# A change to a kernel

A Trainium2 kernel in Tile. Each change is traced through the code before it is run; then its result is given, and at the end why.

## The inputs

From the reference program:

~~~python
D_MODEL = 1024
BATCH = 1
SEQ = 512
DEPTH = 2
DEC_BATCH = 1
DEC_SEQ = 64
PAST_LEN = 1024
CHUNK = 64
EPS = 1e-6
GLA_HEADS = 4
GLA_KEY_DIM = D_MODEL // 2
GLA_VALUE_DIM = D_MODEL
GLA_DK = GLA_KEY_DIM // GLA_HEADS
GLA_DV = GLA_VALUE_DIM // GLA_HEADS
GLA_GATE_RANK = 16
GLA_GATE_NORM = 16.0
SSD_INNER = 2 * D_MODEL
SSD_HEADDIM = 64
SSD_HEADS = SSD_INNER // SSD_HEADDIM
SSD_GROUPS = 4
SSD_DSTATE = 128
CONV_WIDTH = 4
SSD_CONV_DIM = SSD_INNER + 2 * SSD_GROUPS * SSD_DSTATE
N_BRANCH = 2
IN_SPLITS = (GLA_KEY_DIM, GLA_KEY_DIM, GLA_VALUE_DIM, GLA_VALUE_DIM, GLA_GATE_RANK,
             SSD_INNER, SSD_CONV_DIM, SSD_HEADS, N_BRANCH * D_MODEL)
D_IN_PROJ = sum(IN_SPLITS)
PEER_HEADS = 8
PEER_NKEYS = 128
PEER_EXPERTS = PEER_NKEYS * PEER_NKEYS
PEER_DQ = 256
PEER_TOPK = 16
PEER_TOKEN_BLOCK = 128
kernel_name = "hybrid_gla_ssd_peer_streaming_step"
~~~

The reference program's inputs, by name, type and shape:

~~~text
x_prompt: float32 [1, 512, 1024]
x_sample: float32 [1, 64, 1024]
state_gla: float32 [2, 1, 4, 128, 256]
state_ssd: float32 [2, 1, 32, 64, 128]
state_conv: float32 [2, 1, 3, 3072]
c_prompt: float32 [1, 1024]
c_sample: float32 [1, 1024]
w_ada: float32 [2, 1024, 6144]
b_ada: float32 [2, 6144]
norm1_w: float32 [2, 1024]
w_in: float32 [2, 1024, 10288]
gla_gk_w2: float32 [2, 16, 512]
gla_gk_b: float32 [2, 512]
gla_norm_w: float32 [2, 256]
gla_proj: float32 [2, 1024, 1024]
ssd_conv_w: float32 [2, 4, 3072]
ssd_conv_b: float32 [2, 3072]
ssd_dt_bias: float32 [2, 32]
ssd_A_log: float32 [2, 32]
ssd_D: float32 [2, 32]
ssd_norm_w: float32 [2, 2048]
ssd_proj: float32 [2, 2048, 1024]
w_out: float32 [2, 1024, 1024]
norm2_w: float32 [2, 1024]
peer_wq: float32 [2, 1024, 2048]
peer_keys1: float32 [2, 8, 128, 128]
peer_keys2: float32 [2, 8, 128, 128]
peer_u: float32 [2, 16384, 1024]
peer_v: float32 [2, 16384, 1024]
final_norm_w: float32 [1024]
~~~

## The kernel

This version passes the check below. Parts that the changes do not touch are left out, as marked.

~~~python
import math
from contextlib import ExitStack
import concourse.bass as bass
import concourse.tile as tile
from concourse import mybir
from concourse._compat import with_exitstack
F32 = mybir.dt.float32
F32R = mybir.dt.float32r
I32 = mybir.dt.int32
U32 = mybir.dt.uint32
AF = mybir.ActivationFunctionType
ALU = mybir.AluOpType
PSUM = bass.MemoryType.PSUM
DRAM = bass.MemoryType.DRAM
P = 128
L = 2
D = 1024
KB = 8
NS = 64
NP = 512
T = NS + NP
HT = T // 2
EPS = 1e-6
TILES = [(0, NS)] + [(NS + P * i, P) for i in range(NP // P)]
NBLK = 128
EB = 128
GT = 128
TD = T - GT
QTILES = [(TD, GT)] + [(P * i, min(P, TD - P * i)) for i in range((TD + P - 1) // P)]
TG = 64
NG = TD // TG
SB = 2
NB1 = 62
GC = 0.5
G0 = 4
# ... lines 36 to 41 stand in the diff
               ("gnw", 2), ("snw", 16), ("Dc", 16), ("prev", 72), ("fw", 8)):
    SM[_n] = (_off, _off + _w)
    _off += _w
NSM = _off
class Weights:
    def __init__(self, nc, raw, parts, raw_bufs, lead):
        self.nc, self.raw, self.parts = nc, raw, parts
        self.items, self.rt, self.sp = [], {}, {}
        self.nd = self.ns = 0
# ... lines 51 to 56 stand in the diff
    def add(self, aps, pool=None, tag="w"):
        for a in aps:
            self.items.append((a, pool or self.parts, tag))
        return len(self.items) - len(aps)
# ... lines 61 to 67 stand in the diff
    def _split(self, i):
        a, pool, tag = self.items[i]
        pool = pool if pool is self.parts else pool[0]
        w = a.shape[-1]
        r = self.rt.pop(i)
        hi = pool.tile([P, w], F32R, name=f"{tag}hi{i}", tag=tag + "hi")
        lo = pool.tile([P, w], F32R, name=f"{tag}lo{i}", tag=tag + "lo")
        self.nc.scalar.activation(hi, r, AF.Copy)
        self.nc.gpsimd.tensor_tensor(lo, r, hi.bitcast(F32), op=ALU.subtract)
        self.sp[i] = (hi, lo)
    def advance(self, upto):
        while self.ns < min(upto, self.stop, len(self.items)):
            while self.nd <= self.ns:
                self._load(self.nd)
# ... lines 82 to 93 stand in the diff
        for s in st:
            s[2] += s[1]
            while s[3] and s[2] >= 1.0:
                s[2] -= 1.0
                s[3] = next(s[0], None) is not None
    if drain:
        for s in st:
            for _ in s[0]:
                pass
def pace(main, side):
    a = b = 0.0
    for t in main:
        a += t
        while b <= a:
            t = next(side, None)
            if t is None:
                return
            b += t
    for _ in side:
        pass
# ... lines 114 to 117 left out
def hybrid_kernel(ctx, tc, A, O):
    nc = tc.nc
    PE, DV, AC, PO = nc.tensor, nc.vector, nc.scalar, nc.gpsimd
# ... lines 121 to 124 left out
    rawp = pool("rawp", 3)
    wp = pool("wp", 2)
# ... lines 127 to 129 left out
    def ppt(name):
        return pp.tile([P, 2, 512], F32, name=name, tag="pp")
    def pat(name):
        return pa.tile([P, 512], F32, name=name, tag="pa")
    def halves(ap):
        return ap.rearrange("p (a b) -> p a b", a=2)
    iod = cst.tile([P, P], F32, name="iod")
    PO.iota(iod, pattern=[[1, P]], base=0, channel_multiplier=-1, allow_small_or_imprecise_dtypes=True)
    iota = cst.tile([P, P], F32, name="iota")
    PO.iota(iota, pattern=[[1, P]], base=0, channel_multiplier=0, allow_small_or_imprecise_dtypes=True)
# ... lines 140 to 150 left out
    DV.tensor_reduce(sel, ident.rearrange("p (g c) -> p c g", g=4)[:, 0:2, :], axis=mybir.AxisListType.X,
                     op=ALU.add)
    xs_dram = dram.tile([P, KB, T], F32, name="xs_dram")
    g_dram = [dram.tile([NG, P, P, TG], F32, name=f"g_dram{l}") for l in range(L)]
    a_dram = [dram.tile([NB1, P, TD], F32, name=f"a_dram{l}") for l in range(L)]
    W = Weights(nc, rawp, wp, 3, 1)
    def rstd_of(tp, sums, n, eps, name, tags=("rs_v", "rs_r"), bufs=1):
        v = tp.tile([P, T], F32, name=name + "v", tag=tags[0], bufs=bufs)
        for c, ps in sums:
            DV.tensor_scalar(v[:, c], ps, 1.0 / n, eps, op0=ALU.mult, op1=ALU.add)
        r = tp.tile([P, T], F32, name=name + "r", tag=tags[1], bufs=bufs)
# ... lines 162 to 164 left out
        DV.scalar_tensor_tensor(r, v, 1.5, r, op0=ALU.add, op1=ALU.mult)
        return r
    H2 = [slice(0, HT), slice(HT, T)]
    class SumSq:
        def __init__(self, tp, nb, name, tag="sq", bufs=2):
            self.tp, self.nb, self.name, self.tag, self.bufs = tp, nb, name, tag, bufs
            self.ps = [pat(f"{name}{a}") for a in range(2)]
            self.i, self.pend = 0, None
        def square(self, blk):
            sq = self.tp.tile([P, T], F32, name=f"{self.name}q{self.i}", tag=self.tag, bufs=self.bufs)
            AC.activation(sq, blk, AF.Square)
            self.pend = sq
        def more(self, blk):
            sq = self.tp.tile([P, T], F32, name=f"{self.name}m{self.i}", tag=self.tag, bufs=self.bufs)
            AC.activation(sq, blk, AF.Square)
            PO.tensor_add(self.pend, self.pend, sq)
        def mm(self):
            if self.pend is None:
                return
            for a in range(2):
                PE.matmul(self.ps[a][:, :HT], ones, self.pend[:, H2[a]], start=self.i == 0, stop=self.i == self.nb - 1)
            self.i += 1
            self.pend = None
        def sums(self):
# ... lines 189 to 195 stand in the diff
        def scale(k):
            if k < KB:
                t_ = tp.tile([P, T], F32, name=f"{name}t{k}", tag=tags[0], bufs=nb)
                (PO if k % 3 == 1 else DV).tensor_mul(t_, x[:, k, :], r)
                ts[k] = t_
        for k in range(nb - 1):
            scale(k)
        for k in range(KB):
            t_ = ts.pop(k)
            f = (fp or tp).tile([P, T], F32, name=f"{name}f{k}", tag=tags[1], bufs=2)
            for s, c in STR:
                AC.activation(f[:, c], t_[:, c], AF.Identity, scale=sc[:, k, s:s + 1], bias=sh[:, k, s:s + 1])
# ... lines 208 to 216 stand in the diff
        return sm[l][:, a:b]
    def cond_setup():
        c = cst.tile([P, KB, 2], F32, name="adac")
        nc.scalar.dma_start(c, A["cT"].rearrange("p (k s) -> p k s", s=2))
        for l in range(L):
            s_ = cst.tile([P, NSM], F32, name=f"sm{l}")
            nc.scalar.dma_start(s_, A["small"][l])
            sm.append(s_)
            mods.append(cst.tile([P, 48, 2], F32, name=f"mod{l}"))
        th = cst.tile([P, KB, 2], F32, name="adath")
        AC.activation(th, c, AF.Tanh, scale=0.5)
        DV.tensor_scalar(th, th, 0.5, 0.5, op0=ALU.mult, op1=ALU.add)
        cp = cst.tile([P, KB, 32], F32, name="adacp")
        DV.memset(cp, 0.0)
        DV.tensor_mul(cp[:, :, 0:2], th, c)
        silc.append(cp)
        for l in range(L):
            for n in ("convw", "convb", "gnw"):
                DV.tensor_scalar(smc(l, n), smc(l, n), 0.5, None, op0=ALU.mult)
    def ada_gen(tp, l, chunks, bufs):
# ... lines 237 to 239 left out
        def load(i):
            if i < len(todo):
                n, kh = todo[i]
                w = tp.tile([P, 4, 512], F32, name=f"adaw{l}_{n}_{kh}", tag="adaw", bufs=bufs)
                nc.sync.dma_start(w, A["w_ada"][l, n, :, 4 * kh:4 * kh + 4, :])
# ... lines 245 to 248 left out
        for i, (n, kh) in enumerate(todo):
            if kh == 0:
                ps = pat(f"adaps{l}_{n}")
            load(i + bufs - 1)
            w = wt_.pop(i)
            for g in range(4):
                PE.matmul(ps[32 * g:32 * g + 32, :], cp[:, 4 * kh + g, :], w[:, g, :], start=kh == 0,
# ... lines 256 to 259 left out
            r = tp.tile([P, 512], F32, name=f"adar{l}_{n}", tag="adar", bufs=1)
            AC.activation(r, ps, AF.Copy)
            yield 1
            mp = pat(f"adamp{l}_{n}")
            for j in range(4):
                PE.matmul(mp[:, 2 * j:2 * j + 2], r[:, j * P:(j + 1) * P], sel, start=True, stop=True)
            b = slice(4 * n, 4 * n + 4)
            DV.tensor_tensor(m[:, b, :], mp[:, :8].rearrange("p (b s) -> p b s", s=2),
                             smc(l, "b_ada")[:, b].unsqueeze(2).to_broadcast([P, 4, 2]), op=ALU.add)
            for c0, nm in ((2, "n1w"), (8, "n2w")):
                if n in (c0, c0 + 1):
                    o = 4 * (n - c0)
                    DV.scalar_tensor_tensor(m[:, b, :], m[:, b, :], 1.0,
                                            smc(l, nm)[:, o:o + 4].unsqueeze(2).to_broadcast([P, 4, 2]),
                                            op0=ALU.add, op1=ALU.mult)
            if n in (4, 5):
                DV.tensor_scalar(m[:, b, :], m[:, b, :], 0.5, None, op0=ALU.mult)
            yield 1
    def mixer(l, x, r):
# ... lines 279 to 291 stand in the diff
                x = tp.tile([P, KB, T], F32, name=f"x{l}")
                for k in range(KB):
                    nc.sync.dma_start(x[:, k, :], A["xT"][:, k, :])
                ss = SumSq(tp, KB, "x0s")
                for k in range(KB):
                    ss.square(x[:, k, :])
                    ss.mm()
# ... lines 299 to 305 stand in the diff
            xh, xl = src or (hh, hl)
            hi, lo = nxt()
            ps = ppt(f"pj{l}_{cur[0]}")
            for k in range(nk):
                ws = slice(k * mcols, (k + 1) * mcols)
                for j, (w, xx) in enumerate(((hi, xh), (hi, xl), (lo, xh))):
                    for a in range(2):
                        PE.matmul(ps[:mcols, a, :HT], w[:, ws], xx[:, k, H2[a]],
                                  start=k == 0 and j == 0, stop=k == nk - 1 and j == 2)
                if k % 2 == 1 and k < nk - 1:
                    yield 1
            evac(ps)
            yield 1
        mst = ExitStack()
        bg = mst.enter_context(tc.tile_pool(name=f"bg{l}", bufs=1))
        def big(name, slot):
            return bg.tile([P, KB, T], F32, name=f"{name}{l}", tag=f"big{slot}")
        pfp = mst.enter_context(tc.tile_pool(name=f"pf{l}", bufs=2))
        sst = ExitStack()
        sg = sst.enter_context(tc.tile_pool(name=f"sg{l}", bufs=1))
        wk = sst.enter_context(tc.tile_pool(name=f"wk{l}", bufs=2))
        qk = big("qk", 0)
# ... lines 328 to 334 left out
        o_ = slice(32, 64)
        gl = dts[0:16, 1, :]
        xx, de, du, dl = (dts[o_, i, :] for i in range(4))
        dcol = sg.tile([64, 2], F32, name="dcol")
        na = sg.tile([64, 1], F32, name="na")
        gw = sg.tile([16, 512], F32, name="gw", tag="Ss")
        nc.scalar.dma_start(dcol[o_, :], A["dtA"][l])
        nc.scalar.dma_start(gw, A["gkw"][l])
        rst = wk.tile([P, T], F32, name="rst", tag="ext")
        DV.memset(rst, 1.0)
        for c0, n in TILES:
            DV.memset(rst[:, c0:c0 + 1], 0.0)
        att_sb = []
        for i in range(2):
            t_ = sg.tile([P, 4, P], F32, name=f"att{i}")
# ... lines 350 to 357 stand in the diff
            yield 1
            for h in range(4):
                pg = [pat(f"pg{l}_{h}_{a}") for a in range(2)]
                for a in range(2):
                    PE.matmul(pg[a][:, :HT], gw[:, h * P:(h + 1) * P], gl[:, H2[a]], start=True, stop=True)
                    DV.tensor_scalar(u[h][:, H2[a]], pg[a][:, :HT], gkb[:, h:h + 1], -1.0, op0=ALU.add, op1=ALU.mult)
                DV.scalar_tensor_tensor(e[h], u[h], -1.0, u[h], op0=ALU.mult, op1=ALU.max)
                yield 1
            DV.scalar_tensor_tensor(de, xx, -1.0, xx, op0=ALU.mult, op1=ALU.max)
            AC.activation(de, de, AF.Exp, scale=-1.0)
            for h in range(4):
                AC.activation(e[h], e[h], AF.Exp, scale=-1.0)
            AC.activation(na[o_], dcol[o_, 1:2], AF.Exp)
            DV.tensor_scalar(na[o_], na[o_], -1.0, None, op0=ALU.mult)
            DV.tensor_scalar(du, de, 1.0, None, op0=ALU.add)
            yield 1
            AC.activation(dl, du, AF.Ln)
            for h in range(4):
                AC.activation(e[h], e[h], AF.Ln, bias=1.0)
# ... lines 377 to 383 left out
            DV.scalar_tensor_tensor(xx, xx, 0.0, dl, op0=ALU.max, op1=ALU.add)
            DV.tensor_scalar(dl, xx, na[o_], None, op0=ALU.mult)
            yield 1
            for h in range(4):
                DV.scalar_tensor_tensor(u[h], u[h], 0.0, e[h], op0=ALU.max, op1=ALU.add)
                DV.tensor_tensor_scan(bp[:, h, :], rst, u[h], 0.0, op0=ALU.mult, op1=ALU.add)
                yield 1
            for t, (c0, n) in enumerate(TILES):
                pt = pat(f"dtp{l}_{t}")
                PE.transpose(pt[:n, 0:32], xx[:, c0:c0 + n], ident[o_, 32:64])
                PE.transpose(pt[:n, 32:64], dl[:, c0:c0 + n], ident[o_, 32:64])
# ... lines 395 to 397 left out
            for t, (c0, n) in enumerate(TILES):
                pt = pat(f"dtq{l}_{t}")
                PE.matmul(pt[:n, 0:32], ugt[:n, :n], datok[:n, t, :], start=True, stop=True)
                PE.matmul(pt[:, 32:64], ones[:n, :], datok[:n, t, :], start=True, stop=True)
# ... lines 402 to 405 left out
        vt = big("v", 1)[:, 0:8, :].rearrange("p k t -> p (k t)")[:, 0:4 * D].rearrange("p (t c) -> p t c", t=4)
        vs = sg.tile([NS, D], F32, name="vs", tag="Ss")
# ... lines 408 to 410 left out
        def v_evac(ps, b):
            f = pfp.tile([P, T], F32, name=f"vf{b}", tag="pf")
            AC.activation(halves(f), ps[:, :, :HT], AF.Copy)
            pend.append((b, f))
        def v_tr():
            while pend:
                b, f = pend.pop()
                pt, pu = pat(f"vp{l}_{b}"), pat(f"vu{l}_{b}")
                PE.transpose(pu[:NS, :P], f[:, 0:NS], ident)
                for t in range(4):
                    c0 = TILES[t + 1][0]
                    PE.transpose(pt[:, t * P:(t + 1) * P], f[:, c0:c0 + P], ident)
# ... lines 423 to 429 stand in the diff
                for i, _ in enumerate(proj(lambda ps: v_evac(ps, b))):
                    if i == 1:
                        v_tr()
                    yield 1
        cvo = sg.tile([P, 24, 2, 3], F32, name="cvo")
        def conv(ps, cb, dst):
            w, bb, pv = smc(l, "convw"), smc(l, "convb"), smc(l, "prev")
# ... lines 437 to 439 left out
            AC.activation(ext[:, 3:NS + 3], ps[:, 0, 0:NS], AF.Copy)
            AC.activation(ext[:, NS + 6:HT + 6], ps[:, 0, NS:HT], AF.Copy)
            AC.activation(ext[:, HT + 6:T + 6], ps[:, 1, :HT], AF.Copy)
# ... lines 443 to 447 left out
            def tap(i):
                if i == 0:
                    DV.tensor_scalar(c, ext[:, 0:N], w[:, 4 * cb:4 * cb + 1], bb[:, cb:cb + 1],
                                     op0=ALU.mult, op1=ALU.add)
                else:
                    DV.scalar_tensor_tensor(c, ext[:, i:i + N], w[:, 4 * cb + i:4 * cb + i + 1], c,
                                            op0=ALU.mult, op1=ALU.add)
# ... lines 455 to 457 left out
            def fin():
                DV.scalar_tensor_tensor(dst[:, 0:NS], th[:, 0:NS], 1.0, c[:, 0:NS], op0=ALU.add, op1=ALU.mult)
                DV.scalar_tensor_tensor(dst[:, NS:T], th[:, NS + 3:N], 1.0, c[:, NS + 3:N], op0=ALU.add, op1=ALU.mult)
            cq.extend([lambda: (tap(0), tap(1)), lambda: tap(2), act, fin])
        cq = []
        def conv_gen(hf, xs, bc):
            for i in range(12):
                cb = (16 + 2 * hf + i) if i < 2 else (20 + 2 * hf + i - 2) if i < 4 else 8 * hf + i - 4
                dst = bc[:, i, :] if i < 4 else xs[:, i - 4, :]
                it = proj(lambda ps: conv(ps, cb, dst))
                while True:
                    if cq:
                        cq.pop(0)()
                    if next(it, None) is None:
                        break
                    yield 1
            while cq:
                cq.pop(0)()
        def gla_gen():
            S = sg.tile([P, 4, 256], F32, name="Sg")
            nc.scalar.dma_start(S, A["sgla"][l])
            pr = {}
            def prep(t):
                c0, n = TILES[t]
                cs = slice(c0, c0 + n)
# ... lines 483 to 486 left out
                def ex(src, sc, j):
                    e = wk.tile([P, 4, P], F32, name=f"ge{t}_{j}", tag="wt")[:, :, :n]
                    AC.activation(e, src, AF.Exp, scale=sc)
# ... lines 490 to 561 left out
        def ssd_gen(hf, xs, bc):
# ... lines 563 to 599 left out
            for t, (c0, n) in enumerate(TILES):
# ... lines 601 to 625 left out
                def inter(g):
# ... lines 627 to 629 left out
                    pe = pat(f"pe{l}{hf}_{t}_{g}").rearrange("p (b i) -> p b i", b=4)
                    yt = pat(f"yt{l}{hf}_{t}_{g}").rearrange("p (b i) -> p b i", b=4)
                    for b in range(4):
                        PE.matmul(yt[:, b, :n], S[:, 8 * g + 2 * b:8 * g + 2 * b + 2, :].rearrange("p h e -> p (h e)"),
                                  bc[:, 2 + g, cs], start=True, stop=True)
                    for b in range(4):
                        PE.matmul(pe[:, b, :n], ab[:n, 2 * b:2 * b + 2, :].rearrange("p h e -> p (h e)"),
# ... lines 637 to 642 left out
                def y_out(g, yi, yy):
                    if yy is not None:
                        DV.tensor_add(yy[:, :, :n], yy[:, :, :n], yi[:, :, :n])
                        yi = yy
                    for b in range(4):
                        xb = xs[:, 4 * g + b, cs]
                        c = 8 * hf + 4 * g + b
                        DV.scalar_tensor_tensor(xb, xb, Dc[:, c:c + 1], yi[:, b, :n], op0=ALU.mult, op1=ALU.add)
                def state(g):
                    ds = pat(f"sds{l}{hf}_{t}_{g}").rearrange("p (h e) -> p h e", h=8)
                    PE.matmul(ds.rearrange("p h e -> p (h e)"), bt[:n, g, :],
# ... lines 654 to 662 left out
                for g in range(2):
# ... lines 664 to 670 left out
                    yi = pat(f"yi{l}{hf}_{t}_{g}").rearrange("p (b i) -> p b i", b=4)
# ... lines 672 to 678 left out
                    yield 1
                if t == 0 or t == 4:
                    nc.sync.dma_start(O["ssd"][l, 0 if t == 0 else 1, hf], S)
        def gate_evac(ps, y, b):
            th = pfp.tile([P, T], F32, name=f"gth{cur[0]}", tag="pf")
            AC.activation(halves(th), ps[:, :, :HT], AF.Tanh, scale=0.5)
            DV.scalar_tensor_tensor(halves(th), halves(th), 1.0, ps[:, :, :HT], op0=ALU.add, op1=ALU.mult)
            DV.tensor_mul(y[:, b, :], y[:, b, :], th)
# ... lines 687 to 694 stand in the diff
        xs0 = big("xs0_", 2)
        weave(conv_gen(0, xs0, bc0), (gla_gen(), 11 / 46))
        bc1 = sg.tile([P, 4, T], F32, name="bc1", tag="small9_0")
        xs1 = big("xs1_", 1)
        weave(conv_gen(1, xs1, bc1), (ssd_gen(0, xs0, bc0), 31 / 46), (gla_norm(), 12 / 40))
        weave(chain(gate_gen(qk), gate_gen(xs0)), (ssd_gen(1, xs1, bc1), 31 / 62))
        nc.sync.dma_start(O["conv"][l], cvo.rearrange("p a b c -> p (a b c)"))
        sst.close()
        mg = mst.enter_context(tc.tile_pool(name=f"mg{l}", bufs=1))
        def parts(name):
            return (mg.tile([P, KB, T], F32R, name=name + "hi", tag="phi"),
                    mg.tile([P, KB, T], F32R, name=name + "lo", tag="plo"))
        def split(dst, y, b):
            AC.activation(dst[0][:, b, :], y, AF.Copy)
# ... lines 709 to 713 left out
        def norm_gen(xs, hf):
            for g in range(2):
                ss = SumSq(mg, 1, f"sn{l}_{hf}{g}", "ssq")
# ... lines 717 to 719 left out
                r = rstd_of(mg, ss.sums(), 512.0, 4 * EPS, f"sr{hf}{g}")
# ... lines 721 to 726 left out
        oT = parts("oT")
        weave(gate_gen(xs1), (chain(split_gen(oT, qk), norm_gen(xs0, 0)), 22 / 31))
        def sig_gen(src, out):
            for b in range(8):
                th = [None]
                def ev(ps):
                    th[0] = pfp.tile([P, T], F32, name=f"sg{cur[0]}", tag="pf")
                    AC.activation(halves(th[0]), ps[:, :, :HT], AF.Tanh, scale=0.5)
                yield from proj(ev)
                yield from proj(lambda ps: out(b, th[0], ps), src)
        mm = big("m", 0)
        def out_a(b, th, ps):
            DV.scalar_tensor_tensor(halves(mm[:, b, :]), halves(th), 1.0, ps[:, :, :HT], op0=ALU.add, op1=ALU.mult)
        ex = []
        if l == 0:
            ex = [(chain(ada_gen(mg, 0, range(4, 12), 3), ada_gen(mg, 1, range(12), 3)), 82 / 158)]
        side = ex
        weave(sig_gen(oT, out_a), (norm_gen(xs1, 1), 14 / 50), *side, drain=False)
        y0 = parts("y0T")
        for _ in split_gen(y0, xs0):
            pass
        brb = big("brb", 2)
        def sp_gen():
            for b in range(8):
                yield from proj(lambda ps: AC.activation(halves(brb[:, b, :]), ps[:, :, :HT], AF.Copy), y0)
        weave(sp_gen(), *side, drain=False)
        y1 = parts("y1T")
        for _ in split_gen(y1, xs1):
            pass
        x = big("xr", 1)
        nc.sync.dma_start(x, xsrc)
        def out_b(b, th, ps):
            DV.tensor_tensor(halves(brb[:, b, :]), halves(brb[:, b, :]), ps[:, :, :HT], op=ALU.add)
            DV.scalar_tensor_tensor(brb[:, b, :], th, 1.0, brb[:, b, :], op0=ALU.add, op1=ALU.mult)
            DV.tensor_add(mm[:, b, :], mm[:, b, :], brb[:, b, :])
        weave(sig_gen(y1, out_b), *side)
        mT = parts("mT")
        for _ in split_gen(mT, mm):
            pass
        ss = SumSq(mg, KB, f"n2s{l}", "ssq")
        def x_out(ps, b):
            for a, c, s in ((0, slice(0, NS), 0), (0, slice(NS, HT), 1), (1, slice(HT, T), 1)):
                pc = slice(c.start - a * HT, c.stop - a * HT)
                DV.scalar_tensor_tensor(x[:, b, c], ps[:, a, pc], ga1[:, b, s:s + 1], x[:, b, c],
                                        op0=ALU.mult, op1=ALU.add)
            ss.mm()
            ss.square(x[:, b, :])
        for b in range(8):
# ... lines 775 to 780 stand in the diff
            PE.transpose(hps[k // 4][:, (k % 4) * P:(k % 4 + 1) * P], f[:, TD:T], ident)
# ... lines 782 to 791 stand in the diff
        ub, vb = {}, {}
        AH = NB1
        for i in range(AH):
            ub[i] = W.add([A["uT"][l, i]])
        un = AH
        for sb in range(EB // SB):
            for i in range(SB * sb, SB * sb + SB):
                vb[i] = W.add([A["v"][l, i]], vpl, "v")
            if SB * sb >= NB1 - 2 * SB:
                for i in range(un, min(un + SB, EB)):
# ... lines 802 to 807 stand in the diff
        gidx = hp.tile([P, P], I32, name=f"gidx{l}", tag="gidx")
        gw = hp.tile([P, P], F32, name=f"gw{l}", tag="gw")
        agp = [up, 3]
        ag = {}
        def u_gen(b):
            hi, lo = W.get(ub[b])
            ps = pat(f"u{l}_{b}")
            for k in range(KB):
                ws = slice(k * P, (k + 1) * P)
                for j, (w, x) in enumerate(((hi, hh), (hi, hl), (lo, hh))):
                    PE.matmul(ps[:, :TD], w[:, ws], x[:, k, :TD], start=k == 0 and j == 0, stop=k == KB - 1 and j == 2)
                if k % 2 == 1 and k < KB - 1:
# ... lines 820 to 827 left out
        def gather_u():
            for j in range(P):
                g = gp.tile([P, D], F32, name=f"gu{j}", tag="g")
                PO.indirect_dma_start(out=g, out_offset=None, in_=A["u"],
# ... lines 832 to 839 left out
        def dot(j):
            g = gts.pop(j)
            DV.scalar_tensor_tensor(g, g, 1.0, h2t, op0=ALU.mult, op1=ALU.mult, accum_out=act[:, j:j + 1])
        def gather_v():
            AC.activation(act, act, AF.Gelu)
            DV.tensor_mul(gw, gw, act)
            for j in range(P):
                g = gp.tile([P, D], F32, name=f"gv{j}", tag="g")
                PO.indirect_dma_start(out=g, out_offset=None, in_=A["v"].rearrange("l b e d -> (l b e) d"),
# ... lines 849 to 856 left out
            for i in range(2):
                ps = pat(f"gt{l}_{i}")
                for b in range(4):
                    PE.transpose(ps[:, b * P:(b + 1) * P], gacc[:, (4 * i + b) * P:(4 * i + b + 1) * P], ident)
                AC.activation(acc[:, 4 * i:4 * i + 4, TD:T], ps.rearrange("p (b t) -> p b t", b=4), AF.Copy)
            yield 1
        def vadd(j):
            g = gts.pop(j)
            if j == 0:
                DV.tensor_scalar(gacc, g, gw[:, 0:1], None, op0=ALU.mult)
            else:
                DV.scalar_tensor_tensor(gacc, g, gw[:, j:j + 1], gacc, op0=ALU.mult, op1=ALU.add)
        st = ExitStack()
        t1 = st.enter_context(tc.tile_pool(name=f"pk{l}", bufs=1))
        keys = t1.tile([P, 16, P], F32, name="keys")
        nc.scalar.dma_start(keys, A["keys"][l])
        NQ = len(QTILES)
        s = t1.tile([P, NQ, 16, P], F32, name="s")
        v = t1.tile([P, NQ, 16, 16], F32, name="tv")
        ix = t1.tile([P, NQ, 16, 16], U32, name="tix")
        ixf = t1.tile([P, NQ, 8, 2, 16], F32, name="tixf")
        for ti, (c0, n) in enumerate(QTILES):
            if n < P:
                PO.memset(v[n:, ti], 0.0)
                PO.memset(ixf[n:, ti], 0.0)
# ... lines 882 to 888 stand in the diff
                b, qT = sc_q.pop(0)
                for t0 in range(0, NQ, 4):
                    ps = pat(f"sc{l}_{b}_{t0}")
                    for ti in range(t0, min(t0 + 4, NQ)):
                        c0, n = QTILES[ti]
                        PE.matmul(ps[:n, (ti - t0) * P:(ti - t0 + 1) * P], qT[:, c0:c0 + n], keys[:, b, :],
                                  start=True, stop=True)
                    n = min(QTILES[ti][1] for ti in range(t0, min(t0 + 4, NQ)))
                    w = min(4, NQ - t0)
                    AC.activation(s[:n, t0:t0 + w, b, :], ps[:n, :w * P].rearrange("p (t k) -> p t k", t=w), AF.Copy)
                tk_q.append(b)
        def top1():
            while tk_q:
                b = tk_q.pop(0)
                for ti, (c0, n) in enumerate(QTILES):
                    sb_ = s[:n, ti, b, :]
                    for j in range(2):
                        js = slice(8 * j, 8 * j + 8)
                        DV.max(v[:n, ti, b, js], sb_)
                        DV.max_index(ix[:n, ti, b, js], v[:n, ti, b, js], sb_)
# ... lines 909 to 922 stand in the diff
                        top1()
                wq_evac(ps, b)
        wq_gen()
        def top2_gen():
            yield 2.5
            scores()
            yield 2.5
# ... lines 930 to 933 left out
            for ti, (c0, n) in enumerate(QTILES):
# ... lines 935 to 939 left out
            for eng, dst, src in ((DV, cand, vv), (DV, cid, xv)):
                dst = dst.rearrange("p t h c -> p (t h) c")
                o = 0
                for a, w in enumerate(LENS):
                    eng.tensor_tensor(dst[:, :, o:o + w], src[:, :, 0, a:a + 1].to_broadcast([P, R, w]),
                                      src[:, :, 1, 0:w], op=ALU.add)
                    o += w
                eng.tensor_tensor(dst[:, :, o:o + 8], src[:, :, 0, 8:16],
                                  src[:, :, 1, 0:1].to_broadcast([P, R, 8]), op=ALU.add)
            yield 6
            for ti, (c0, n) in enumerate(QTILES):
                sc = t1.tile([P, 8, 16], F32, name=f"tsc{ti}", tag="tsc", bufs=2)
                px = t1.tile([P, 8, 16], U32, name=f"tpx{ti}", tag="tpx")
                pf = t1.tile([P, 8, 16], F32, name=f"tpf{ti}", tag="tpf", bufs=2)
                eid = t1.tile([P, 8, 16], F32, name=f"teid{ti}", tag="teid", bufs=3)
                for h in range(8):
                    cd = cand[:n, ti, h, :]
                    for j in range(2):
                        js = slice(8 * j, 8 * j + 8)
                        DV.max(sc[:n, h, js], cd)
                        DV.max_index(px[:n, h, js], sc[:n, h, js], cd)
                        if j == 0:
                            DV.match_replace(cd, sc[:n, h, js], cd, -3.0e38)
                DV.tensor_copy(pf[:n], px[:n])
                yield 9.0
                eqs = {}
                for h in range(8 + 3):
                    if h < 8:
                        eq = t1.tile([P, 16, NC_], F32, name=f"teq{ti}_{h}", tag="teq", bufs=4)
                        DV.tensor_tensor(eq[:n], pf[:n, h, :].unsqueeze(2).to_broadcast([n, 16, NC_]),
# ... lines 970 to 975 left out
                    if h >= 3:
                        DV.tensor_reduce(eid[:n, h - 3, :], eqs.pop(h - 3)[:n], axis=mybir.AxisListType.X, op=ALU.add)
# ... lines 978 to 980 left out
                DV.tensor_tensor(g, sc[:n], sc[:n, :, 0:1].to_broadcast([n, 8, 16]), op=ALU.subtract)
                if lag:
                    lag.pop(0)()
# ... lines 984 to 991 left out
        def tail(ti, c0, n, g, tr, eid):
# ... lines 993 to 1008 left out
            def tp():
# ... lines 1010 to 1013 left out
            late.append(tp)
        gst = ExitStack()
        gtp = [None]
        def g_gen():
# ... lines 1018 to 1020 left out
            def finish(p):
                stg, q, oa, ob, gi = p
                ps = pat(f"gb{l}_{gi}_{q}").rearrange("p (t i) -> p t i", t=4)
                for j in range(4):
                    PE.matmul(ps[:, j, :], ob[:, j, :], oa[:, j, :], start=True, stop=True)
                AC.activation(stg[:, :, 4 * q:4 * q + 4].rearrange("p i t -> p t i"), ps, AF.Copy)
                if q == TG // 4 - 1:
                    nc.scalar.dma_start(g_dram[l][gi], stg)
            for gi in range(NG):
                stg = gt.tile([P, P, TG], F32, name=f"stg{gi}", tag="stg", bufs=2)
                for q in range(TG // 4):
# ... lines 1032 to 1037 left out
                    elif q % 4 == 2:
                        for j in range(4):
                            AC.activation(oa[:, j, :], iota, AF.Abs, scale=-1.0, bias=sT[:, 0, t0 + j:t0 + j + 1])
                        AC.activation(oa, oa, AF.Relu, scale=-1.0, bias=1.0)
# ... lines 1042 to 1048 left out
                    pend.append((stg, q, oa, ob, gi))
                    if len(pend) > 3:
                        finish(pend.pop(0))
# ... lines 1052 to 1063 left out
        for _ in uit:
            pass
        gst.close()
        pst.close()
        accp = ExitStack()
        acx = accp.enter_context(tc.tile_pool(name=f"acx{l}", bufs=1))
        acc = acx.tile([P, KB, T], F32, name=f"acc{l}")
        dst_ = ExitStack()
        dp = dst_.enter_context(tc.tile_pool(name=f"dp{l}", bufs=1))
        gp = dst_.enter_context(tc.tile_pool(name=f"gp{l}", bufs=5))
        act = dp.tile([P, P], F32, name="act")
# ... lines 1075 to 1081 stand in the diff
        def load_g(sb):
            if sb < NSB:
                t_ = dp.tile([P, NG, SB * TG], F32, name=f"gt{sb}", tag="gt", bufs=3)
                nc.sync.dma_start(
                    t_, g_dram[l].rearrange("g p i t -> p g i t")[:, :, sb * SB:(sb + 1) * SB, :]
                    .rearrange("p g i t -> p g (i t)"))
                gtile[sb] = t_
# ... lines 1089 to 1093 left out
        ws = {}
        wpend = []
        def weights_of(sb):
            if sb >= NSB:
                return
            gs = gtile.pop(sb)
            for i in range(SB):
                b = sb * SB + i
                a = ag.pop(b)
# ... lines 1103 to 1107 left out
                AC.activation(wh, w, AF.Copy)
                wpend.append((b, w, wh, wl))
        def weights_lo():
            while wpend:
                b, w, wh, wl = wpend.pop(0)
                DV.tensor_tensor(wl, w, wh.bitcast(F32), op=ALU.subtract)
                ws[b] = (wh, wl)
        def v_gen():
# ... lines 1116 to 1120 left out
            for sb in range(NSB):
                load_g(sb + 2)
                vs_ = [W.get(vb[sb * SB + i]) for i in range(SB)]
# ... lines 1124 to 1128 left out
                for dq in range(KB // 2):
                    ps = ppt(f"vo{l}_{sb}_{dq}")
                    for a in range(2):
                        ds_ = slice((2 * dq + a) * P, (2 * dq + a + 1) * P)
                        for i in range(SB):
                            vh, vl = vs_[i]
                            wh, wl = ws[sb * SB + i]
                            for j, (vv_, ww) in enumerate(((vh, wh), (vh, wl), (vl, wh))):
                                PE.matmul(ps[:, a, :TD], vv_[:, ds_], ww,
# ... lines 1138 to 1141 left out
                    else:
                        DV.tensor_tensor(d2, d2, ps[:, :, :TD], op=ALU.add)
# ... lines 1144 to 1151 left out
                    if us and dq % 2 == 1:
                        yield from us.pop(0)
                for i in range(SB):
                    ws.pop(sb * SB + i)
        ga2 = m[:, 40:48, :]
        sq_ = []
        def combine(dq):
            if not sq_:
                sq_.append(SumSq(dp, KB, f"xo{l}", "wf"))
            for b in (2 * dq, 2 * dq + 1):
                for s_, c in STR:
                    DV.scalar_tensor_tensor(acc[:, b, c], acc[:, b, c], ga2[:, b, s_:s_ + 1], xb[b][:, c],
                                            op0=ALU.mult, op1=ALU.add)
# ... lines 1165 to 1167 left out
        def load_x(dq):
            for b in (2 * dq, 2 * dq + 1):
                t_ = dp.tile([P, T], F32, name=f"xb{b}", tag="ag", bufs=3 * SB)
                nc.sync.dma_start(t_, xs_dram[:, b, :])
                xb[b] = t_
        nsteps = 4 * NSB + 4 * (EB - AH)
        weave(v_gen(), (chain(gather_u(), gather_v()), 262 / (nsteps - 40)))
        ss = sq_[0]
        if l + 1 < L:
            nc.sync.dma_start(xs_dram, acc)
        r = rstd_of(acx, ss.sums(), D, EPS, f"xr{l}")
        W.widen(None)
        dst_.close()
# ... lines 1181 to 1191 stand in the diff
    ctx_x[0].close()
def _lay(i):
    import numpy as np
    f = lambda a: np.ascontiguousarray(np.asarray(a, dtype=np.float32))
    g = {k: np.asarray(v) for k, v in i.items()}
    def blocks(w):
        n = w.shape[1] // P
        return w.reshape(w.shape[0] // P, P, n, P).transpose(2, 1, 0, 3).reshape(n, P, -1)
    def col(w):
        return w.reshape(-1, P).T
    A = {}
    x = np.concatenate([g["x_sample"][0], g["x_prompt"][0]], 0)
    A["xT"] = x.T.reshape(KB, P, T).transpose(1, 0, 2)
    c = np.concatenate([g["c_sample"], g["c_prompt"]], 0)
    A["cT"] = c.T.reshape(KB, P, 2).transpose(1, 0, 2).reshape(P, KB * 2)
    A["w_ada"] = g["w_ada"].reshape(L, KB, P, 12, 512).transpose(0, 3, 2, 1, 4)
    small, wblk, wgd = [], [], []
    for l in range(L):
        w = g["w_in"][l]
        o = np.cumsum([0, 512, 512, 1024, 1024, 16, 2048, 3072, 32, 2048])
        q, k, v, go, gl, z, xbc, dt, gt = [w[:, o[j]:o[j + 1]] for j in range(9)]
        gd = np.concatenate([gl, np.zeros((D, 16), w.dtype), dt], 1)
        wgd.append(gd.reshape(KB, P, 64).transpose(1, 0, 2).reshape(P, KB * 64))
        bx = blocks(xbc)
        bz, bg, bt = blocks(z), blocks(go), blocks(gt)
        gp, sp0, sp1 = blocks(g["gla_proj"][l]), blocks(g["ssd_proj"][l][:1024]), blocks(g["ssd_proj"][l][1024:])
        h0 = [16, 17, 20, 21] + list(range(8))
        h1 = [18, 19, 22, 23] + list(range(8, 16))
        seq = [blocks(q), blocks(k), blocks(v), bx[h0], bx[h1], bg, bz[:8], bz[8:],
               np.stack([bt[:8], gp], 1).reshape(16, P, -1), sp0,
               np.stack([bt[8:], sp1], 1).reshape(16, P, -1), blocks(g["w_out"][l]), blocks(g["peer_wq"][l])]
        wblk.append(np.concatenate(seq, 0))
# ... lines 1224 to 1226 left out
        small.append(np.concatenate([
# ... lines 1228 to 1230 left out
    A["small"] = np.stack(small)
    A["wblk"] = np.stack(wblk)
    A["wgd"] = np.stack(wgd)
    A["gkw"] = g["gla_gk_w2"]
    A["dtA"] = np.stack([g["ssd_dt_bias"], g["ssd_A_log"]], -1)
    A["sgla"] = g["state_gla"][:, 0].transpose(0, 2, 1, 3).reshape(L, P, 4, 256)
    A["sssd"] = g["state_ssd"][:, 0].transpose(0, 3, 1, 2).reshape(L, P, 2, 16, 64).transpose(0, 2, 1, 3, 4)
    A["keys"] = np.stack([g["peer_keys1"], g["peer_keys2"]], 2).transpose(0, 4, 1, 2, 3).reshape(L, P, 16, P)
    A["uT"] = g["peer_u"].reshape(L, EB, P, KB, P).transpose(0, 1, 4, 3, 2).reshape(L, EB, P, KB * P)
    A["u"] = g["peer_u"].reshape(L * EB * P, D)
    A["v"] = g["peer_v"].reshape(L, EB, P, D)
    return {k: f(v) for k, v in A.items()}
_OUTS = {"y": (P, KB, T), "gla": (L, 2, P, 4, 256), "ssd": (L, 2, 2, P, 16, 64), "conv": (L, P, 144)}
def _unlay(r):
    import numpy as np
    y = np.asarray(r["y"]).transpose(1, 0, 2).reshape(D, T).T
    gla = np.asarray(r["gla"]).transpose(0, 1, 3, 2, 4)
    ssd = np.asarray(r["ssd"]).transpose(0, 1, 2, 4, 5, 3).reshape(L, 2, 32, 64, P)
    cv = np.asarray(r["conv"]).reshape(L, P, 24, 2, 3).transpose(0, 3, 4, 2, 1).reshape(L, 2, 3, 3072)
# ... lines 1250 to 1253 left out
def _build(shapes):
    import concourse.bacc as bacc
    nc = bacc.Bacc("TRN2", target_bir_lowering=False, num_devices=1)
    A = {k: nc.dram_tensor("in_" + k, s, F32, kind="ExternalInput").ap() for k, s in shapes.items()}
# ... lines 1258 to 1261 left out
def kernel(**inputs):
    from concourse.bass_utils import run_bass_kernel_spmd as run
    A = _lay(inputs)
# ... lines 1265 to 1267 left out
~~~

## The check

Each version is built for the chip and then run in the instruction-level simulator with its race detector on. The run must end, and the outputs must be finite and agree with the reference within bounds. A version can fail by a data race, a semaphore race, a deadlock, NaN or inf, wrong values, a read of memory that it has not written, or a refusal by the build. The simulator fills memory that was never written with NaN and refuses most reads of bytes that still belong to an earlier tile. Tile gives a tile its slot at its first write; tiles of one tag take their slots in the order in which the code first writes them, while other ready work may be reordered; a deadlock over slots is found when the kernel is built.

## Change 1, to the kernel above

~~~diff
--- before.py
+++ after.py
@@ -36,6 +36,7 @@
 TL = 3.0
 LENS = [16, 8, 5, 4, 3, 2, 2, 2]
 NC_ = 50
+NF1, NF2 = 4, 3
 SM = {}
 _off = 0
 for _n, _w in (("b_ada", 48), ("n1w", 8), ("n2w", 8), ("convw", 96), ("convb", 24), ("gkb", 4),
@@ -51,6 +52,7 @@
         self.rb, self.lead = raw_bufs, lead
         self.stop = 1 << 30
         self.extra, self.nl = None, -1
+        self.narrow = 1 << 30
     def widen(self, pool):
         self.extra, self.nl = pool, -1
         self.rb = 5 if pool else 3
@@ -61,7 +63,7 @@
     def _load(self, i):
         a = self.items[i][0]
         self.nl += 1
-        src = self.raw if self.extra is None or self.nl % 5 < 3 else self.extra
+        src = self.raw if self.extra is None or i >= self.narrow or self.nl % 5 < 3 else self.extra
         r = src.tile([P, a.shape[-1]], F32, name=f"raw{i}", tag="raw")
         self.nc.sync.dma_start(r, a)
         self.rt[i] = r
@@ -82,12 +84,17 @@
                 self.nd += 1
             self._split(self.ns)
             self.ns += 1
-        while self.nd < min(self.ns + self.rb, len(self.items)):
+        while self.nd < min(self.ns + (3 if self.nd >= self.narrow else self.rb), len(self.items)):
             self._load(self.nd)
             self.nd += 1
     def get(self, i):
         self.advance(i + 1 + self.lead)
         return self.sp.pop(i)
+class Slots:
+    def __init__(self, *tiles):
+        self.free = list(tiles)
+    def tile(self, shape, dtype, name=None, tag=None):
+        return self.free.pop(0)[:, :shape[-1]]
 def weave(main, *sides, drain=True):
     st = [[g, r, 0.0, True] for g, r in sides]
     for _ in main:
@@ -189,7 +196,7 @@
             self.mm()
             return [(H2[a], self.ps[a][:, :HT]) for a in range(2)]
     STR = ((0, slice(0, NS)), (1, slice(NS, T)))
-    def modulate(tp, x, r, sc, sh, name, keep=None, fp=None, tags=("nt", "nf"), nb=3):
+    def modulate(tp, x, r, sc, sh, name, keep=None, fp=None, tags=("nt", "nf"), nb=3, each=None):
         hi = hp.tile([P, KB, T], F32R, name=name + "hi", tag="hhi")
         lo = hp.tile([P, KB, T], F32R, name=name + "lo", tag="hlo")
         ts = {}
@@ -208,9 +215,23 @@
             scale(k + nb - 1)
             DV.tensor_copy(hi[:, k, :], f)
             DV.tensor_tensor(lo[:, k, :], f, hi[:, k, :].bitcast(F32), op=ALU.subtract)
+            if each is not None:
+                each(k, hi, lo)
             if keep is not None:
                 keep(k, f)
         return hi, lo
+    def fan(blocks):
+        def each(k, xh, xl):
+            for (hi, lo), mc, ps in blocks:
+                ws = slice(k * mc, (k + 1) * mc)
+                for j, (w, xx) in enumerate(((hi, xh), (hi, xl), (lo, xh))):
+                    for a in range(2):
+                        PE.matmul(ps[a][:mc, :HT], w[:, ws], xx[:, k, H2[a]], start=k == 0 and j == 0,
+                                  stop=k == KB - 1 and j == 2)
+        return each
+    def pair(name):
+        t_ = ppt(name)
+        return [t_[:, a, :] for a in range(2)]
     sm, mods, mps, silc = [], [], [], []
     def smc(l, n):
         a, b = SM[n]
@@ -279,13 +300,14 @@
         m = mods[l]
         sh1, sc1, ga1 = m[:, 0:8, :], m[:, 8:16, :], m[:, 16:24, :]
         W.lead = 1
-        base = W.add([A["wgd"][l]] + [A["wblk"][l, i] for i in range(NBLK)])
+        base = bases[l]
         cur = [base]
         def nxt():
             i = cur[0]
             cur[0] += 1
             return W.get(i)
-        W.advance(base + 1)
+        if l == 0:
+            W.advance(base + 1)
         xsrc = A["xT"] if l == 0 else xs_dram
         with tc.tile_pool(name=f"nm{l}", bufs=1) as tp:
             if x is None:
@@ -299,7 +321,15 @@
                 r = rstd_of(tp, ss.sums(), D, EPS, "x0")
                 for _ in ada_gen(tp, 0, range(4), 4):
                     pass
-            hh, hl = modulate(tp, x, r, sc1, sh1, f"n1_{l}")
+            alts[l][0].append(Slots(*(tp.tile([P, D], F32R, name=f"alt{l}_{i}") for i in range(4))))
+            W.stop = base + NF1
+            pj = []
+            for i in range(NF1):
+                mc = 64 if i == 0 else P
+                ps = pair(f"f{l}_{i}") if i < 2 else [pat(f"f{l}_{i}_{a}") for a in range(2)]
+                pj.append((nxt(), mc, ps))
+            hh, hl = modulate(tp, x, r, sc1, sh1, f"n1_{l}", each=fan(pj))
+            W.stop = 1 << 30
         if l > 0:
             ctx_x[0].close()
         def proj(evac, src=None, nk=KB, mcols=P):
@@ -350,8 +380,9 @@
             PO.memset(t_, 0.0)
             att_sb.append(t_)
         def gd_evac(ps):
-            AC.activation(halves(gl), ps[:16, :, :HT], AF.Copy)
-            AC.activation(halves(xx), ps[o_, :, :HT], AF.Identity, bias=dcol[o_, 0:1])
+            for a in range(2):
+                AC.activation(gl[:, H2[a]], ps[a][:16, :HT], AF.Copy)
+                AC.activation(xx[:, H2[a]], ps[a][o_, :HT], AF.Identity, bias=dcol[o_, 0:1])
         def gd_gen():
             gkb = smc(l, "gkb")
             u, e = [gdt[:, h, :] for h in range(4)], [gdt[:, 4 + h, :] for h in range(4)]
@@ -423,7 +454,7 @@
                 DV.tensor_copy(vt[:, :, b * P:(b + 1) * P], pt.rearrange("p (t c) -> p t c", t=4))
                 DV.tensor_copy(vs[:, b * P:(b + 1) * P], pu[:NS, :P])
         def qkv_gen():
-            for b in range(8):
+            for b in range(NF1 - 1, 8):
                 sc = 128.0 ** -0.5 if b < 4 else 1.0
                 yield from proj(lambda ps: AC.activation(halves(qk[:, b, :]), ps[:, :, :HT], AF.Copy, scale=sc))
             for b in range(8):
@@ -687,8 +718,10 @@
         def gate_gen(y):
             for b in range(8):
                 yield from proj(lambda ps: gate_evac(ps, y, b))
-        for _ in proj(gd_evac, mcols=64):
-            pass
+        gd_evac(pj[0][2])
+        for b in range(NF1 - 1):
+            for a in range(2):
+                AC.activation(qk[:, b, H2[a]], pj[b + 1][2][a][:, :HT], AF.Copy, scale=128.0 ** -0.5)
         weave(qkv_gen(), (gd_gen(), 26 / 60))
         v_tr()
         bc0 = sg.tile([P, 4, T], F32, name="bc0", tag="bc0")
@@ -775,6 +808,7 @@
             for _ in proj(lambda ps: x_out(ps, b), mT):
                 pass
         nc.scalar.dma_start(xs_dram, x)
+        spare = parts("spare")
         h2t = hp.tile([P, D], F32, name=f"h2t{l}", tag="h2t")
         hps = [pat(f"h2p{l}_{i}") for i in range(2)]
         def keep(k, f):
@@ -782,10 +816,18 @@
             if k % 4 == 3:
                 AC.activation(h2t[:, (k // 4) * 512:(k // 4 + 1) * 512], hps[k // 4], AF.Copy)
         r = rstd_of(mg, ss.sums(), D, EPS, f"n2r{l}")
-        h2 = modulate(mg, x, r, m[:, 32:40, :], m[:, 24:32, :], f"n2_{l}", keep, pfp, ("ssq", "pf"), 2)
+        alts[l][1].append(Slots(*(t_.rearrange("p k t -> p (k t)")[:, i * D:(i + 1) * D]
+                               for i in range(NF2 - 2) for t_ in spare)))
+        W.stop = cur[0] + NF2
+        pq = []
+        for i in range(NF2):
+            ps = pair(f"fq{l}_{i}") if i < 2 else [pat(f"fq{l}_{i}_{a}") for a in range(2)]
+            pq.append((nxt(), P, ps))
+        h2 = modulate(mg, x, r, m[:, 32:40, :], m[:, 24:32, :], f"n2_{l}", keep, pfp, ("ssq", "pf"), 2, fan(pq))
+        W.stop = 1 << 30
         mst.close()
-        return h2, h2t, nxt
-    def peer(l, h2, h2t, nxt):
+        return h2, h2t, nxt, [q_[2] for q_ in pq]
+    def peer(l, h2, h2t, nxt, pq):
         hh, hl = h2
         m = mods[l]
         vpl = [None]
@@ -802,6 +844,8 @@
                     ub[i] = W.add([A["uT"][l, i]])
                 un = min(un + SB, EB)
         W.stop = vb[0]
+        if l + 1 < L:
+            add_mixer(l + 1)
         pst = ExitStack()
         up = pst.enter_context(tc.tile_pool(name=f"up{l}", bufs=1))
         sT = up.tile([P, 3, TD], F32, name="sT")
@@ -882,7 +926,8 @@
         sc_q, tk_q = [], []
         def wq_evac(ps, b):
             qT = t1.tile([P, T], F32, name=f"qT{b}", tag="qT", bufs=3)
-            AC.activation(halves(qT), ps[:, :, :HT], AF.Copy)
+            for a in range(2):
+                AC.activation(qT[:, H2[a]], ps[a][:, :HT], AF.Copy)
             sc_q.append((b, qT))
         def scores():
             while sc_q:
@@ -909,14 +954,16 @@
                         if j == 0:
                             DV.match_replace(sb_, v[:n, ti, b, js], sb_, -3.0e38)
         def wq_gen():
-            for b in range(16):
+            for b, ps in enumerate(pq):
+                wq_evac(ps, b)
+            for b in range(NF2, 16):
                 hi, lo = nxt()
-                ps = ppt(f"wq{l}_{b}")
+                ps = pair(f"wq{l}_{b}")
                 for k in range(KB):
                     ws = slice(k * P, (k + 1) * P)
                     for j, (w, x) in enumerate(((hi, hh), (hi, hl), (lo, hh))):
                         for a in range(2):
-                            PE.matmul(ps[:, a, :HT], w[:, ws], x[:, k, H2[a]],
+                            PE.matmul(ps[a][:, :HT], w[:, ws], x[:, k, H2[a]],
                                       start=k == 0 and j == 0, stop=k == KB - 1 and j == 2)
                     if k == 3:
                         scores()
@@ -1075,7 +1122,8 @@
         gacc = dp.tile([P, D], F32, name="gacc")
         agp[:] = [dp, 3 * SB]
         vpl[0] = dst_.enter_context(tc.tile_pool(name=f"vp{l}", bufs=2 * SB))
-        W.stop, W.lead = 1 << 30, 2
+        W.stop, W.lead = (bases[l + 1] + 2 if l + 1 < L else 1 << 30), 2
+        W.narrow = W.stop - 2
         W.widen(dst_.enter_context(tc.tile_pool(name=f"rq{l}", bufs=2)))
         NSB = EB // SB
         gtile = {}
@@ -1181,11 +1229,21 @@
         ctx_x[0] = accp
         return acc, r
     ctx_x = [None]
+    bases, alts = {}, {}
+    def add_mixer(l):
+        first, second = alts[l] = [], []
+        w = [A["wgd"][l]] + [A["wblk"][l, i] for i in range(NBLK)]
+        bases[l] = W.add(w[:2])
+        W.add(w[2:NF1], first)
+        q0 = 1 + NBLK - 16
+        W.add(w[NF1:q0 + 2])
+        W.add(w[q0 + 2:q0 + NF2], second)
+        W.add(w[q0 + NF2:])
+    add_mixer(0)
     cond_setup()
     x = r = None
     for l in range(L):
-        h2, h2t, nxt = mixer(l, x, r)
-        x, r = peer(l, h2, h2t, nxt)
+        x, r = peer(l, *mixer(l, x, r))
     for k in range(KB):
         DV.scalar_tensor_tensor(x[:, k, :], x[:, k, :], smc(0, "fw")[:, k:k + 1], r, op0=ALU.mult, op1=ALU.mult)
         nc.sync.dma_start(O["y"][:, k, :], x[:, k, :])
~~~

### Trace

1. The diff, hunk by hunk.
 - Constants: `NF1, NF2 = 4, 3`.
 - `Weights`: a `narrow` index that keeps later raw loads in `rawp`, three ahead.
 - `Slots`: hands out slices of prepared tiles.
 - `modulate`: a hook `each(k, hi, lo)`, called before `keep`. `fan` runs several projections inside it, k outermost. `pair` gives two one-bank views of a `pp` tile.
 - `mixer` start: items come from `bases[l]`; four `alt` tiles; four weight blocks taken before `modulate`; PSUM from two `pp` and four `pa` tiles.
 - `gd_evac`, `qkv_gen`, the evacuation lines: per-half copies, with blocks 0..2 of q skipped.
 - `mixer` end: `spare` (tags phi, plo), three blocks `pq` taken before the second `modulate`; PSUM two `pp`, two `pa`.
 - `peer`: `add_mixer(l + 1)`, `wq_gen` from block 3, stop and narrow limits.
 - The tail: `add_mixer` registers items with the lists `first` and `second`.

2. Item registration. Layer 0 has wgd at index 0 and wblk at 1..128. `W.add(w[:2])` gives 0 and 1; `W.add(w[2:NF1], first)` gives 2 and 3; q0 = 1 + 128 - 16 = 113, so `W.add(w[NF1:q0 + 2])` gives 4..114; `second` covers 115; the rest is 116..128. The order is intact, 129 items. The counts match: 1 + 3 blocks in the first fan, 5 more q/k blocks from `range(3, 8)`, and wq blocks 113..115 in the second fan, then `range(3, 16)`.

3. Which pool do items 2, 3 and 115 get? `add` stores `(a, pool or self.parts, tag)`. At that time `first, second = alts[l] = [], []` are empty. An empty list is false, so `pool or self.parts` yields `self.parts`, the pool `wp`. The later `alts[l][0].append(Slots(...))` changes a list that no item refers to. The older `vpl = [None]` has one element and is true, so that use was sound. In `_split`, `pool if pool is self.parts else pool[0]` therefore picks `wp` for items 2, 3 and 115, and no `Slots` tile is ever written. All fan weights take tags whi and wlo of `wp`, made by `pool("wp", 2)`: two slots per tag.

4. First fan, layer 0. `W.advance(base + 1)` and then `nxt()` four times, with `W.stop = 4`, trace the splits of items 0..3 before `modulate`. hi0 and hi1 hold both slots; hi2 needs hi0 released, that is after block 0's last matmul at k = 7. Is this a cycle? Block 0 at k = 7 needs hh[:, 7], which needs f7. The f tiles (tag nf, two buffers) are read only by the two `DV` lines here, because `keep` is None. DV and AC work on f is ready without blocks 2 and 3, and ready PE work may be reordered past the waiting matmuls of block 2. The accumulators of the four blocks are separate PSUM tiles. Blocks 0 and 1 can finish k = 0..7, then hi2 and hi3 are written and blocks 2 and 3 follow. No other `pa` tile is first written between them. No cycle is shown; the intended overlap is merely lost.

5. Raw loads around it. With ns = 4 loads go to item 6, on three raw slots. raw5 waits for raw2, which waits for hi2's split; that chain ends in step 4's progress. No x or ada load depends on it. It closes.

6. Evacuation of the first fan. `pj[0][2]` is a pair of [P, 512] views; `ps[a][:16, :HT]` and `ps[a][o_, :HT]` are 272 columns, within one bank, read by ACT; the outputs are SBUF. Block b of q is `pj[b + 1]`, scaled by 128**-0.5 as before. Closes by those lines. Accumulation: each half has its own bank, with start at k = 0, j = 0, so no first matmul clears another group's bits; the Trainium skill's PSUM page makes that clearing bank-wide, and each bank holds one group.

7. Second fan. cur[0] = 113, `W.stop = 116`. Splits 113, 114 and 115 are traced before `modulate`. hi113 and hi114 hold the two whi slots. hi115 waits for the release of hi113, which is block 0's matmul at k = 7.

8. What must happen for block 0 to reach k = 7? Here `keep` is given, and f comes from `fp` = `pfp`, tag pf, `bufs=2`. Per k: f is written by AC, hi and lo by DV, then `each(k, hi, lo)`, then `keep(k, f)`, which does `PE.transpose(hps[k // 4][...], f[:, TD:T], ident)`. So f0 is released only after the transpose of k = 0, and f2 needs f0's slot.

9. Can the transpose of k = 0 run ahead of block 2? It is the first write of hps[0], a `pat` tile (tag pa). Block 2's accumulators, `[pat(f"fq{l}_{i}_{a}") for a in range(2)]`, have the same tag. `each` comes before `keep`, so at k = 0 the code first writes fq_2_0 and fq_2_1, and then hps[0]. The order of `tile()` calls (hps earlier) does not count; the slot is given at first write, and tiles of one tag are first written in code order. So the transpose cannot be moved ahead of block 2's first matmul, even with `pa` slots free.

10. The chain closes:
 - the transpose of f0 waits for the first write of fq_2_0;
 - that matmul reads hi115, which waits for hi113's slot;
 - hi113 is released after block 0's matmul at k = 7, which reads hh[:, 7];
 - hh[:, 7] is copied from f7, and f7 needs earlier pf slots; f2 already waits for f0;
 - f0 waits for its transpose.
 At most f0 and f1 can be written, so blocks 0 and 1 get no further than k = 0 and 1. The cycle does not depend on timing: each edge is a slot or data dependency, and no reordering removes it. The number of `pa` buffers (line left out) does not matter.

11. Would `Slots` have broken it? With `second` honoured, item 115 would take slices of `spare` and hi115 would not wait for hi113. Step 3's line prevents that, because the item already holds `wp`.

12. Remaining places. `wq_evac` over pairs: `ps[a][:, :HT]` for both fan and loop tiles, legal. `narrow` for layer 0 is `bases[1]`: loads from there use `rawp`, so none lands in the rq pool that `dst_.close()` ends. For the last layer `W.stop` is 1 << 30 and narrow is out of reach. Items `bases[1]` and the next are split into `wp` during the v phase, where the u tiles have gone. These close.

13. Weighing. Steps 4 to 6 and 12 give no fault. Step 10 gives a certain slot cycle in layer 0's second `modulate`, found when the kernel is scheduled at build, before any value is computed. The forecast is a deadlock caused by the empty list in `pool or self.parts`.

Verdict before the run: it deadlocks (chance of passing: 6 in 100).

### Result

The version deadlocked.

~~~text
DeadlockException: Deadlock detected!
Tile whi2_282 (needed by I-284, InstActivation from kernel.py::77) is waiting for a slot of tag 'whi' of pool 'wp' (bufs=2); all of that tag's slots are held by whi0_120, whi1_275.
Tile raw5_286 (needed by I-287, InstDMACopy from kernel.py::68) is waiting for a slot of tag 'raw' of pool 'rawp' (bufs=3); all of that tag's slots are held by raw2_126, raw3_128, raw4_279.
If the tiles on a line above must be live at the same time, raise bufs= for their tag or give some of them another tag.
  line 1323, in kernel: nc = _build({k: v.shape for k, v in A.items()})
  line 1317, in _build: with tile.TileContext(nc) as tc:
~~~

## Trying a fix

Step 3 found it: `pool or self.parts` discards the empty list `first`. Hence `whi2_282` asks `wp` for a third slot beside `whi0_120` and `whi1_275`, and `raw5_286` waits behind `raw2_126`. Items 2, 3 and 115 need their lists kept; testing for `None` cures all three.

~~~diff
--- before.py
+++ after.py
@@ -59,5 +59,5 @@
     def add(self, aps, pool=None, tag="w"):
         for a in aps:
-            self.items.append((a, pool or self.parts, tag))
+            self.items.append((a, self.parts if pool is None else pool, tag))
         return len(self.items) - len(aps)
     def _load(self, i):
~~~

Items 2 and 3 now take the four `alt` tiles, and item 115 takes two `spare` slices, so each fan has all its weights without a third `wp` slot. Both `Slots` objects are appended before their splits, and the counts are exact. PSUM accumulators are already distinct. The remaining risks are SBUF space for 16 KiB of `alt` tiles per partition, and a fault in the later layer handover that this deadlock hid. Chance of passing: 87 in 100.

The patched version passed the check.

The run confirms that keeping the empty list lets the whole program build and pass, though not on a chip. The one-line patch cures the fault for the check, adds no ordering and gives up no part of the change. It also serves layer 1, whose items are registered through the same `add`. The failing run shows the first fan stuck without its `Slots` list; neither run shows whether the second fan would have deadlocked without its own.

## Why change 1 failed

An empty list is false in Python, so `pool or self.parts` cannot tell a list to be filled later from a missing argument. Because the default is chosen in `add`, appending `Slots` afterwards reaches no item. Before the change the only list passed was `vpl = [None]`, which has one element and is true, and each projection took one weight block at a time, so two slots per tag were enough.

On a chip. The build stops while the instructions are being ordered, so no program exists and nothing reaches a chip.

The trace in hindsight. The cause in step 3 is right, but the trace put the failure at the wrong fan.

Step 4, "No cycle is shown", "Blocks 0 and 1 can finish k = 0..7" and "the intended overlap is merely lost", is false: the build stopped in the first fan. Step 4 counted on ready work being moved past the wait; the message prints the slot waits and not what kept block 0's later matmuls from going first, so that part of the cycle is not shown.

Step 5, "that chain ends in step 4's progress", is false, since the raw load is stuck too. Step 13, "Steps 4 to 6 and 12 give no fault", falls with them. Step 6, "272 columns", is a miscount: `HT` is `T // 2` = 576 // 2 = 288, which is still within one bank.

The cycle of step 10 in the second `modulate` was never reached, as the build stopped on the earlier tile, and the patched version gives item 115 its own slices.

To carry over. When a change passes a list that is filled later through a default written as `pool or default`, check whether the list is empty at the call. Where several weight tiles must be live through one loop, compare their number with the tag's slots, and do not rely on reordering to free one.
